# A change to a kernel

A Trainium2 kernel in Tile. Each change is traced through the code before it is run; then its result is given, and at the end why.

## The inputs

From the reference program:

~~~python
D_MODEL = 1024
BATCH = 1
SEQ = 256
DEPTH = 2
GRID_W = 64
CTX_LEN = 256
LN_EPS = 1e-5
HEAD_DIM = 64
N_HEADS_A = D_MODEL // (2 * HEAD_DIM)
V_DIM = 2 * HEAD_DIM
QK_W = N_HEADS_A * 2 * HEAD_DIM
V_W = N_HEADS_A * V_DIM
ATTN_OUT = V_W
ATTN_SCALE = HEAD_DIM ** -0.5
Q_BLOCK = 128
ROPE_BASE = 10000.0
ROPE_AXIS_PAIRS = HEAD_DIM // 4
CHUNK = 128
SGU_GROUPS = 4
SGU_W = D_MODEL // 2
SGU_GC = SGU_W // SGU_GROUPS
AB_IN = 2 * QK_W + V_W + 2 * SGU_W
AB_OUT = ATTN_OUT + SGU_W
AB_SPLITS = [QK_W, 2 * QK_W, 2 * QK_W + V_W, 2 * QK_W + V_W + SGU_W]
POOL_WINDOWS = (2, 4, 8, 16)
N_POOL_GROUPS = len(POOL_WINDOWS)
POOL_W = D_MODEL
POOL_GC = POOL_W // N_POOL_GROUPS
P_HEADS = 8
N_KEYS = 128
N_EXPERTS = N_KEYS * N_KEYS
P_TOPK = 16
D_KEY = 256
D_KEY_HALF = D_KEY // 2
PEER_BLOCK = 128
N_MIXERS = 2
N_MOBA = (DEPTH + 1) // 2
N_GDN = DEPTH // 2
MOBA_HEAD_DIM = 128
MOBA_HEADS = D_MODEL // MOBA_HEAD_DIM
MOBA_WIDTH = MOBA_HEADS * MOBA_HEAD_DIM
MOBA_BLOCK = 256
def setup_inputs(seed=0):
    out = dict(first_inputs(seed))
    for name, value in second_inputs(seed + 1).items():
        if name != "x":
            out[name + "_2"] = value
    return out
def setup_inputs(seed=0):
    import zlib
    import numpy as np
    out = dict(_drawn_inputs(seed))
    spreads = {}
    factors = {'ada_b': 2.736,
     'diff_lam': 5.426,
     'diff_norm_g': 7.489,
     'sgu_ln_g': 8.0,
     'sgu_ln_b': 29.767,
     'sgu_b': 7.094,
     'pool_scale': 4.979,
     'ln_g_2': 11.692,
     'ln_b_2': 12.06,
     'gdn_norm_w_2': 49.764}
    for name, (base, spread) in spreads.items():
        noise = np.random.default_rng([zlib.crc32(name.encode()), seed]).standard_normal(out[name].shape)
        drawn = base * np.exp(spread * noise) if base else spread * noise
        out[name] = __import__('jax').numpy.asarray(drawn.astype(out[name].dtype))
    for name, factor in factors.items():
        out[name] = (out[name] * factor).astype(out[name].dtype)
    return out
~~~

## The kernel

This version passes the check below. Parts that the changes do not touch are left out, as marked.

~~~python
import math
from contextlib import ExitStack
import numpy as np
import concourse.bass as bass
import concourse.tile as tile
from concourse import mybir
from concourse._compat import with_exitstack
from concourse.masks import make_identity
F32 = mybir.dt.float32
F32R = mybir.dt.float32r
I32 = mybir.dt.int32
U32 = mybir.dt.uint32
AF = mybir.ActivationFunctionType
ALU = mybir.AluOpType
AX = mybir.AxisListType
PSUM = bass.MemoryType.PSUM
P = 128
T = 256
NT = 2
D = 1024
KC = 8
ALPHA = 4.0 ** 0.25
LN_EPS = 1e-5
RMS_EPS = 1e-6
L2_EPS = 1e-6
LAM_INIT = 0.8 - 0.6 * math.exp(-0.3 * 0)
NE = 128
TOPK = 16
NPRE = 128
PRE_DVE = 1.6
G_STEP = 0.5
RAW = 4
WARM = (24, 16, 6)
WB = 3
class Net:
    def __init__(self, ctx, tc, a):
        self.ctx, self.tc, self.nc, self.a = ctx, tc, tc.nc, a
        ep = ctx.enter_context
        self.const = ep(tc.tile_pool(name="const", bufs=1))
        self.state = ep(tc.tile_pool(name="state", bufs=1))
        self.stream = ep(tc.tile_pool(name="stream", bufs=1))
        self.small = ep(tc.tile_pool(name="small", bufs=2))
        self.ps = ep(tc.tile_pool(name="ps", bufs=4, space=PSUM))
        self.uid = 0
        nc = self.nc
        self.ident = self.const.tile([P, P], F32, name="ident")
        make_identity(nc, self.ident)
        self.cols = self.const.tile([P, a["cols"].shape[1]], F32, name="cols")
        nc.scalar.dma_start(self.cols, a["cols"])
        self.mhalf = self.const.tile([P, 8], F32, name="mhalf")
        nc.vector.memset(self.mhalf, -0.5)
        self.dram = ep(tc.tile_pool(name="dram", bufs=1, space=bass.MemoryType.DRAM))
# ... lines 53 to 56 left out
        self.held = 0
    def nm(self, s):
        self.uid += 1
        return f"{s}{self.uid}"
    def col(self, key, i=0, n=None):
        o, w = COLS[key]
        n = w if n is None else n
        return self.cols[:, o + i:o + i + n]
    def acc(self):
        return self.ps.tile([P, 512], F32, tag="acc", name=self.nm("acc"))
    def mm(self):
        return self.ps.tile([P, 512], F32, tag="mm", name=self.nm("mm"))
    def raw(self, src, n=1024):
        r = self.stream.tile([P, 1024], F32, tag="raw", name=self.nm("raw"), bufs=RAW)
        self.nc.sync.dma_start(r[:, :n], src)
        return r
    def split_w(self, raw):
        nc = self.nc
        w1 = self.stream.tile([P, 1024], F32R, tag="w1", name=self.nm("w1"), bufs=WB)
        w2 = self.stream.tile([P, 1024], F32R, tag="w2", name=self.nm("w2"), bufs=WB)
        nc.scalar.activation(w1, raw, AF.Copy)
        nc.vector.tensor_tensor(w2, raw, w1.bitcast(F32), op=ALU.subtract)
        return w1, w2
    def weights(self, src):
        if self.pre is not None:
            w, self.pre = self.pre, None
            return w
        if self.held:
            self.held -= 1
            with self.tc.issue_after(self.tail[0]), self.tc.issue_after(self.tail[1]):
                return self.split_w(self.raw(src))
        return self.split_w(self.raw(src))
    def ahead(self, s):
        a = self.a
        src = {1: lambda: a["peer_wq"][0, 0], 2: lambda: a["pool_w_in"][0, 0], 3: lambda: a["peer_wq"][1, 0],
               4: lambda: a["moba_vz"][0, 0], 5: lambda: a["gdn_qkv"][8]}
        if s in src and s <= self.end:
            self.pre = self.split_w(self.raw(src[s]()))
    def split_a(self, pool, src, n, tag, x1=None, x2=None):
        nc = self.nc
        if x1 is None:
            x1 = pool.tile([P, n], F32R, tag=tag + "1", name=self.nm(tag))
            x2 = pool.tile([P, n], F32R, tag=tag + "2", name=self.nm(tag))
        for o in range(0, n, 512):
            s = slice(o, min(o + 512, n))
            nc.scalar.activation(x1[:, s], src[:, s], AF.Copy)
            nc.vector.tensor_tensor(x2[:, s], src[:, s], x1[:, s].bitcast(F32), op=ALU.subtract)
        return x1, x2
    def mm3(self, ps, l, r, start, stop):
        mm = self.nc.tensor.matmul
        mm(ps, l[0], r[0], start=start, stop=False)
        mm(ps, l[0], r[1], start=False, stop=False)
        mm(ps, l[1], r[0], start=False, stop=stop)
    def lin_steps(self, src, nkb, acts, pss):
        nw = self.weights(src[0])
        for kb in range(nkb):
            w, nw = nw, self.weights(src[kb + 1]) if kb + 1 < nkb else None
            for (h, t), ps in zip(acts, pss):
                for k in range(2):
                    kc = kb * 2 + k
                    self.mm3(ps, [x[:, kc, t * P:(t + 1) * P] for x in h], [x[:, k * 512:(k + 1) * 512] for x in w],
                             kc == 0, kc == nkb * 2 - 1)
            yield
    def out_steps(self, s, src, h, order=(0, 1, 2, 3), bank=None):
        pcs = self.pieces(bank or self.acc)
        n = len(order)
        seq = [(nb, i) for lo in range(2) for nb in range(2) for i in (range(n - 2 - nb) if lo == 0 else range(n - 2 - nb, n))]
        ws = {}
        def split(x):
            if x < len(seq):
                nb, i = seq[x]
                ws[x] = self.weights(src[nb, order[i]])
        def product(x, t, nb, c, ps):
            i = seq[x][1]
            w = ws[x]
            for k in range(2):
                kc = order[i] * 2 + k
                self.mm3(ps, [z[:, kc, t * P:(t + 1) * P] for z in h],
                         [z[:, k * 512 + c.start:k * 512 + c.stop] for z in w], i == 0 and k == 0, i == n - 1 and k == 1)
        split(0)
        self.mix_begin()
        for x in range(len(seq) - 2):
            split(x + 1)
            if x == len(seq) - 3:
                split(x + 2)
            for pc in pcs:
                if pc[1] == seq[x][0]:
                    product(x, *pc)
                    if seq[x] == (0, n - 1):
                        self.mix(*pc)
            yield
        x = len(seq) - 2
        self.ahead(s + 1)
        for pc in pcs:
            if pc[1] == 1:
                for y in (x, x + 1):
                    product(y, *pc)
                self.mix(*pc)
        yield
    def out_linear(self, *args):
        for _ in self.out_steps(*args):
            pass
    def lin_nat(self, src, nkb, acts, bank=None):
        pss = [(bank or self.acc)() for _ in acts]
        for _ in self.lin_steps(src, nkb, acts, pss):
            pass
        return pss
    def lin_tr(self, src, h, w=None):
        w = w or self.weights(src)
        ps = self.mm()
        for kc in range(KC):
            self.mm3(ps[:, :T], [x[:, kc * P:(kc + 1) * P] for x in w], [x[:, kc, :] for x in h], kc == 0, kc == KC - 1)
        return ps[:, :T]
    def ada_rows(self, g, late=None):
        nc = self.nc
        ps = self.acc()
        for kc in range(KC):
            if late is not None and kc == KC - 1:
                late()
            for hf in range(2):
                r = self.raw(self.a["ada"][g, kc, hf])
                for jj in range(2):
                    j = hf * 2 + jj
# ... lines 180 to 184 left out
        nc.vector.tensor_tensor(rows, ps, rows, op=ALU.add)
        pt = self.mm()
        for b in range(4):
            nc.tensor.transpose(pt[:, b * P:(b + 1) * P], rows[:, b * P:(b + 1) * P], self.ident)
        nr = 2 if g == 0 else 1
        c = self.const.tile([P, nr, 2, KC], F32, name=self.nm("adac"))
        for r in range(nr):
# ... lines 192 to 195 left out
        if g > 0:
            d = self.dram.tile([4, 512], F32, name=self.nm("adar"))
# ... lines 198 to 202 left out
    def silu_c(self, r):
        nc = self.nc
        x = self.raw(self.a["c_rows"][r:r + 1].to_broadcast([P, D]))
        cb = [self.mm() for _ in range(2)]
        for i in range(2):
            nc.scalar.activation(cb[i], x[:, i * 512:(i + 1) * 512], AF.Silu)
        return cb
    def ada_cols(self, i, cb):
        nc = self.nc
        c = self.const.tile([P, KC], F32, name=self.nm("adac"))
        part = self.small.tile([P, 2, KC], F32, tag="adap", name=self.nm("adap"))
        for k in range(KC):
# ... lines 215 to 218 left out
            if k == KC - 1:
# ... lines 220 to 222 left out
                if i % 3 == 2:
                    d = self.dram.tile([KC, P], F32, name=self.nm("adag"))
# ... lines 225 to 227 left out
    def load_gate(self, s):
        d = self.gates[s]
        self.gate = self.stream.tile([P, D], F32, tag="raw", name=self.nm("gate"), bufs=RAW)
        k = d.shape[0]
        self.nc.sync.dma_start(self.gate.rearrange("p (k c) -> p k c", k=k), d[None].to_broadcast([P, k, D // k]))
    def vec(self, i, r=0):
        return self.vecs[i, r]
    def affine(self, s):
        nc = self.nc
        ab = self.small.tile([P, 2, KC], F32, tag="ab", name=self.nm("ab"))
        g, b = self.col("ln_g", (s - 1) * KC, KC), self.col("ln_b", (s - 1) * KC, KC)
        nc.vector.scalar_tensor_tensor(ab[:, 0], self.vec(3 * s + 1), 1.0, g, op0=ALU.add, op1=ALU.mult)
        nc.vector.scalar_tensor_tensor(ab[:, 1], self.vec(3 * s + 1), 1.0, b, op0=ALU.add, op1=ALU.mult)
        nc.vector.tensor_tensor(ab[:, 1], ab[:, 1], self.vec(3 * s), op=ALU.add)
        return ab
    def rstd(self, var, n, scale, eps):
        nc = self.nc
        v = self.small.tile([P, n], F32, tag=f"rv{n}", name=self.nm("rv"), bufs=3)
        nc.vector.tensor_scalar(v, var, scale, eps, op0=ALU.mult, op1=ALU.add)
        r = self.small.tile([P, n], F32, tag=f"rs{n}", name=self.nm("rs"), bufs=3)
        nc.gpsimd.tensor_tensor(r, v, self.mhalf[:, :n], op=ALU.pow)
        return r
    def new_h(self):
        h1 = self.state.tile([P, KC, T], F32R, tag="h1", name=self.nm("h1"))
        h2 = self.state.tile([P, KC, T], F32R, tag="h2", name=self.nm("h2"))
        return h1, h2
    def pieces(self, bank, halves=True):
        cs = {(0, 0): [(0, 512)], (0, 1): [(0, 512)], (1, 0): [(0, 512)], (1, 1): [(0, 256), (256, 512)] if halves else [(0, 512)]}
        return [(t, nb, slice(*c), (bank if c[0] == 0 else self.mm)()[:, :c[1] - c[0]]) for (t, nb), l in cs.items() for c in l]
    def mix_begin(self):
        self.stat = [(self.small.tile([P, 4, 6], F32, tag="bn", name=self.nm("bn")), []) for _ in range(NT)]
        self.mom = [None, None]
    def mix(self, t, nb, c, y):
        nc = self.nc
        z, (st, n) = self.xs[t], self.stat[t]
        f = slice(nb * 512 + c.start, nb * 512 + c.stop)
        nc.vector.tensor_tensor(y, y, self.gate[:, f], op=ALU.mult)
        nc.vector.scalar_tensor_tensor(z[:, f], z[:, f], ALPHA, y, op0=ALU.mult, op1=ALU.add)
        nc.vector.bn_stats(st[:, len(n)], z[:, f])
        n.append(f)
        if t == 1 and self.mom[0] is not None:
            self.mix_end(0)
        if f.stop == D:
            mv = self.small.tile([P, 2], F32, tag="mv", name=self.nm("mv"))
            nc.vector.bn_aggr(mv, st[:, :len(n)])
            self.mom[t] = mv, self.rstd(mv[:, 1:2], 1, 1.0, LN_EPS)
            if t == 1:
                self.mix_end(1)
    def mix_end(self, t):
# ... lines 277 to 280 left out
        nmr = self.small.tile([P, 1], F32, tag="nmr", name=self.nm("nmr"))
# ... lines 282 to 289 left out
        k = (832, 704)[t]
        c = slice(k, D)
        nc.scalar.activation(z[:, c], z[:, c], AF.Identity, bias=nmr, scale=r)
        nc.gpsimd.tensor_tensor(z[:, c], z[:, c], g[:, c], op=ALU.mult)
        nc.gpsimd.tensor_tensor(z[:, c], z[:, c], b[:, c], op=ALU.add)
        c = slice(0, k)
        nc.vector.scalar_tensor_tensor(z[:, c], z[:, c], mv[:, 0:1], g[:, c], op0=ALU.subtract, op1=ALU.mult)
        nc.vector.scalar_tensor_tensor(z[:, c], z[:, c], r, b[:, c], op0=ALU.mult, op1=ALU.add)
        nc.sync.dma_start(self.a["out"][t], z)
    def keep_warm(self, ps, n):
        for _ in range(n):
            self.tc.keep_in_program_order(self.nc.tensor.matmul(ps, self.ident, self.ident, start=True, stop=True))
    def restart(self, s, pool, h=None):
        nc = self.nc
        self.held = 2 if self.pre is not None else 0
        ab = self.affine(s)
        h = h or self.new_h()
        hf = pool.tile([P, KC * T], F32, tag="b0", name=self.nm("hf")).rearrange("p (k t) -> p k t", k=KC)
        gb = pool.tile([P, 2 * D], F32, tag="b1", name=self.nm("lngb")).rearrange("p (x d) -> p x d", x=2)
        nc.sync.dma_start(gb, self.a["ln_rows"][s - 1:s].to_broadcast([P, 2, D]))
        pts = [self.mm().rearrange("p (k t c) -> p k t c", k=2, t=NT) for _ in range(KC // 2)]
        self.keep_warm(pts[0][:, 0, 0], WARM[s % 2])
        for t in range(NT):
            for q, pt in enumerate(pts):
                for k in range(2):
                    kc = q * 2 + k
                    nc.tensor.transpose(pt[:, k, t], self.xs[t][:, kc * P:(kc + 1) * P], self.ident)
        self.keep_warm(self.acc()[:, :P], WARM[2])
        for q, pt in enumerate(pts):
            kc = q * 2
            i0 = nc.scalar.activation(hf[:, kc], pt[:, 0].rearrange("p t c -> p (t c)"), AF.Identity,
                                 bias=ab[:, 1, kc:kc + 1], scale=ab[:, 0, kc:kc + 1])
            i1 = nc.vector.tensor_scalar(hf[:, kc + 1], pt[:, 1].rearrange("p t c -> p (t c)"),
                                    ab[:, 0, kc + 1:kc + 2], ab[:, 1, kc + 1:kc + 2], op0=ALU.mult, op1=ALU.add)
            for k in ((kc, kc + 1), (kc + 1, kc + 2)) if q == 0 else ((kc, kc + 2),):
                k = slice(*k)
                self.split_a(None, *(z[:, k].rearrange("p k t -> p (k t)") for z in (hf,)), (k.stop - k.start) * T, "",
                             *(z[:, k].rearrange("p k t -> p (k t)") for z in h))
        self.tail = i0.ins, i1.ins
        for t in range(NT):
            x = self.xs[t]
            nc.gpsimd.tensor_tensor(x, x, gb[:, 0], op=ALU.mult)
            nc.gpsimd.tensor_tensor(x, x, gb[:, 1], op=ALU.add)
        return h, hf
    def start(self, pool):
        nc, a = self.nc, self.a
        self.cc = pool.tile([P, KC, 32], F32, name="cc")
        nc.vector.memset(self.cc, 0.0)
        nc.scalar.activation(self.cc[:, :, 0:2], self.col("cvec").rearrange("p (k r) -> p k r", r=2), AF.Silu)
        xin = pool.tile([P, 4, D], F32, tag="V", name="xin")
        self.srcs = [xin[:, 2 * i:2 * i + 2].rearrange("p a (k t) -> p (a k) t", t=T) for i in range(2)]
        self.xs = [self.state.tile([P, D], F32, tag=f"xs{t}", name=self.nm("xs")) for t in range(NT)]
        for _ in self.ada_rows(0, lambda: self.load_in(0, "xT")):
            pass
        h = self.new_h()
        self.modulated_in(0, h)
        return h
    def load_in(self, r, n):
        x = self.srcs[r]
        for o in (0, KC // 2):
            self.nc.sync.dma_start(x[:, o:o + KC // 2], self.a[n][:, o:o + KC // 2])
    def modulated_in(self, r, h):
        sc = self.small.tile([P, KC], F32, tag="sc0", name=self.nm("sc0"))
        self.nc.vector.tensor_scalar(sc, self.vec(1, r), 1.0, None, op0=ALU.add)
        x = self.srcs[r]
        self.modulated(x, x, sc, self.vec(0, r), h)
    def modulated(self, src, f, sc, sh, h):
        nc = self.nc
        for q in range(KC // 2):
            k = 2 * q
            nc.scalar.activation(f[:, k], src[:, k], AF.Identity, bias=sh[:, k:k + 1], scale=sc[:, k:k + 1])
            k = 2 * q + 1
            nc.vector.tensor_scalar(f[:, k], src[:, k], sc[:, k:k + 1], sh[:, k:k + 1], op0=ALU.mult, op1=ALU.add)
            self.split_a(None, *(z[:, 2 * q:2 * q + 2].rearrange("p k t -> p (k t)") if z is not None else None
                                 for z in (f,)), 512, "",
                         *(z[:, 2 * q:2 * q + 2].rearrange("p k t -> p (k t)") for z in h))
    def mixer_ab(self, h, pool, bd):
# ... lines 367 to 369 left out
        hc = tuple(bd.tile([P, KC, T], F32R, name=f"c{i}") for i in range(2))
        ca = [(hc, t) for t in range(NT)]
        rope = pool.tile([P, NT, 2, 64], F32, name="rope")
        nc.sync.dma_start(rope, a["rope"])
        sgu_b = self.col("sgu_b")
        lam4 = pool.tile([P, 4, 64], F32, name="lam4")
        sgu_w = pool.tile([P, 4, P], F32, name="sgu_w")
        sgu_ln = pool.tile([P, 2, 512], F32, name="sgu_ln")
        qT = pool.tile([P, 2, 8, T], F32, name="qT")
        nc.gpsimd.memset(qT[64:128, 0], 0.0)
        nc.gpsimd.memset(qT[0:64, 1], 0.0)
        kT = pool.tile([P, 8, 2 * T], F32, name="kT")
        V = pool.tile([P, 4, D], F32, tag="V", name="V")
        def g4(n):
            return pool.tile([P, D], F32, tag="g4", name=self.nm(n), bufs=6)
        def roped(ps, t, o):
            x = ps.rearrange("p (g u f) -> p g u f", g=8, u=2)
            m = pool.tile([P, 512], F32, tag="rm", name=self.nm("rm"), bufs=2)
            o4, m4 = (z.rearrange("p (g u f) -> p g u f", g=8, u=2) for z in (o, m))
            cs, sn = (rope[:, t, i].rearrange("p (u f) -> p u f", u=2) for i in range(2))
            nc.vector.tensor_tensor(o4, x, cs[:, None].to_broadcast([P, 8, 2, 32]), op=ALU.mult)
            for u in range(2):
                nc.vector.tensor_tensor(m4[:, :, u], x[:, :, 1 - u], sn[:, None, u].to_broadcast([P, 8, 32]), op=ALU.mult)
            nc.gpsimd.tensor_tensor(o, o, m, op=ALU.add)
        def half(x, nb):
            return x[:, nb * 512:nb * 512 + 512]
        qn = [g4("qn") for _ in range(NT)]
        kn = [g4("kn") for _ in range(4)]
        for nb in range(2):
# ... lines 399 to 403 left out
        for t in range(NT):
            nc.sync.dma_start(self.xs[t], a["x"][t])
        nc.sync.dma_start(lam4, a["diff_lam"].to_broadcast([P, 4, 64]))
        nc.sync.dma_start(sgu_w, a["sgu_w"])
        nc.sync.dma_start(sgu_ln, a["sgu_ln"].to_broadcast([P, 2, 512]))
        for nb in range(2):
            for i, ps in enumerate(self.lin_nat(w[2 + nb], 4, xa + ca, self.mm)):
                if i >= 2:
                    nc.scalar.copy(half(kn[i - 2], nb), ps)
                else:
                    roped(ps, i, half(kn[2 + i], nb))
            for i, ps in enumerate(self.lin_nat(w[4 + nb], 4, ca + xa)):
                nc.scalar.copy(V[:, i, nb * 512:nb * 512 + 512], ps)
        def turn_q(nb, t):
            pt = self.mm()
            for j in range(4):
                nc.tensor.transpose(pt[:, j * P:(j + 1) * P], qn[t][:, (4 * nb + j) * P:(4 * nb + j + 1) * P], self.ident)
            for m in range(2):
                r = slice(64 * m, 64 * m + 64)
                nc.scalar.mul(qT[r, m, nb * 4:nb * 4 + 4, t * P:(t + 1) * P], pt.rearrange("p (j t) -> p j t", j=4)[r], 0.125)
        def turn_k(nb, i):
            pt = self.mm()
            for j in range(4):
                nc.tensor.transpose(pt[:, j * P:(j + 1) * P], kn[i][:, (4 * nb + j) * P:(4 * nb + j + 1) * P], self.ident)
            nc.vector.tensor_copy(kT[:, nb * 4:nb * 4 + 4, i * P:(i + 1) * P], pt.rearrange("p (j t) -> p j t", j=4))
        for nb in range(2):
# ... lines 430 to 433 left out
        u = [pool.tile([P, 512], F32, name=f"sgu_u{t}") for t in range(NT)]
        cat = pool.tile([P, 2, 12, T], F32R, name="cat")
        gv = []
        pu, pv = self.lin_nat(w[6], 4, xa), self.lin_nat(w[7], 4, xa)
        for t in range(NT):
            nc.scalar.activation(u[t], pu[t], AF.Gelu_apprx_tanh)
            v = pool.tile([P, 512], F32, tag="rm", name=f"sgu_v{t}", bufs=2)
            nc.scalar.activation(v, pv[t], AF.Gelu_apprx_tanh)
            gv.append(v)
        for t, v in enumerate(gv):
            st = self.small.tile([P, 6], F32, tag="bn1", name=self.nm("bn"))
            nc.vector.bn_stats(st, v)
            mv = self.small.tile([P, 2], F32, tag="mv", name=self.nm("mv"))
# ... lines 447 to 451 left out
        def spatial(t):
            v = gv[t]
            ps = self.acc()
            for g in range(4):
                c = slice(g * P, (g + 1) * P)
                nc.tensor.matmul(ps[:, c], sgu_w[:, g], v[:, c], start=True, stop=True)
            for g in range(4):
                c = slice(g * P, (g + 1) * P)
                nc.vector.scalar_tensor_tensor(u[t][:, c], ps[:, c], sgu_b[:, g:g + 1], u[t][:, c], op0=ALU.add, op1=ALU.mult)
        def to_cat(src, c, scale):
            pt = self.acc()
            for k in range(2):
                for t in range(NT):
                    nc.tensor.transpose(pt[:, k * T + t * P:k * T + (t + 1) * P], src(t, k), self.ident)
            cf = pool.tile([P, 512], F32, tag="rm", name=self.nm("cf"), bufs=2)
            if scale is None:
                nc.scalar.copy(cf, pt)
            else:
                nc.scalar.activation(cf, pt, AF.Identity, scale=scale)
            self.split_a(None, cf, 512, "", *(cat[:, i, c:c + 2].rearrange("p k t -> p (k t)") for i in range(2)))
        lp = pool.tile([P, 2, 64], F32, name="lp")
        nc.vector.tensor_tensor(lp, lam4[:, 0::2], lam4[:, 1::2], op=ALU.mult)
        ls = pool.tile([P, 2], F32, name="ls")
        nc.vector.tensor_reduce(ls, lp, axis=AX.X, op=ALU.add)
        nc.scalar.activation(ls, ls, AF.Exp)
        nlam = pool.tile([P, 1], F32, name="nlam")
        nc.vector.scalar_tensor_tensor(nlam, ls[:, 1:2], -LAM_INIT, ls[:, 0:1], op0=ALU.add, op1=ALU.subtract)
        ng = pool.tile([P, 1], F32, name="ng")
        nc.vector.tensor_scalar(ng, self.col("diff_norm_g"), 1.0 - LAM_INIT, None, op0=ALU.mult)
        o_sb = [g4("o_sb").rearrange("p (h e) -> p h e", h=8) for t in range(NT)]
        def probs(hd, t):
            pr = g4("pr").rearrange("p (m k) -> p m k", m=2)
            z = self.small.tile([P, 2], F32, tag="az", name=self.nm("az"), bufs=3)
            nm = self.small.tile([P, 2], F32, tag="amx", name=self.nm("amx"), bufs=3)
# ... lines 486 to 490 left out
            rz = self.small.tile([P, 2], F32, tag="arz", name=self.nm("arz"), bufs=4)
            f = self.small.tile([P, 1], F32, tag="af", name=self.nm("af"), bufs=3)
# ... lines 493 to 496 left out
        def turned(hd, t, pr, rz):
            pt = self.acc()
            for k in range(4):
                nc.tensor.transpose(pt[:, k * P:(k + 1) * P], pr[:, 0, k * P:(k + 1) * P], self.ident)
            aT = pool.tile([P, 4, P], F32, tag="aT", name=self.nm("aT"), bufs=3)
            nc.scalar.copy(aT.rearrange("p k t -> p (k t)"), pt)
            return hd, t, aT, rz
        def values(hd, t, aT, rz):
            po = self.acc()
            for k in range(4):
                nc.tensor.matmul(po[:, :P], aT[:, k], V[:, k, hd * P:(hd + 1) * P], start=k == 0, stop=k == 3)
            sq = pool.tile([P, P], F32, tag="asq", name=self.nm("asq"))
            ssq = self.small.tile([P, 1], F32, tag="assq", name=self.nm("assq"), bufs=3)
            nc.scalar.activation(sq, po[:, :P], AF.Square, scale=rz[:, 0:1], accum_out=ssq)
            r = self.rstd(ssq, 1, 1.0 / P, LN_EPS)
            nc.vector.tensor_scalar(o_sb[t][:, hd], po[:, :P], rz[:, 0:1], r, op0=ALU.mult, op1=ALU.mult)
        def ada():
            for g in (1, 2):
                yield from self.ada_rows(g)
        ada = ada()
        items = [(hd, t) for hd in range(8) for t in range(NT)]
        s1 = s2 = None
        for i in range(len(items) + 2):
            n1 = probs(*items[i]) if i < len(items) else None
            n2 = turned(*s1) if s1 else None
            if s2:
                values(*s2)
            s1, s2 = n1, n2
            next(ada, None)
            if i in (3, 4):
                spatial(i - 3)
            if i in (6, 7):
                to_cat(lambda t, k: u[t][:, (2 * (i - 6) + k) * P:(2 * (i - 6) + k + 1) * P], 8 + 2 * (i - 6), None)
            if i >= 8 and i % 4 == 0:
                to_cat(lambda t, k, q=(i - 8) // 4: o_sb[t][:, 2 * q + k], (i - 8) // 2, ng)
        for _ in ada:
            pass
        self.load_gate(0)
        ws = a["ab_w_out"]
        to_cat(lambda t, k: o_sb[t][:, 6 + k], 6, ng)
        self.out_linear(0, ws, [cat[:, i] for i in range(2)], (4, 5, 0, 1, 2, 3))
    def peer(self, li, s, pool):
        nc, a, tc = self.nc, self.a, self.tc
        U, Vt = a["peer_u"][li], a["peer_v"][li]
        sel = pool.tile([P, 4, T], F32, name=self.nm("sel"))
        spill = self.dram.tile([NPRE, P, T], F32, name=self.nm("spill"))
        h = self.new_h()
        pre = {"w": [], "next": 0, "done": 0}
        def prep():
            if pre["next"] < NPRE:
                pre["w"].append(self.split_w(self.raw(U[pre["next"]])))
                pre["next"] += 1
        def pre_tile(more=2):
            j = pre["done"]
# ... lines 551 to 557 left out
            for kc in range(KC):
                self.mm3(ps[:, :T], [x[:, kc * P:(kc + 1) * P] for x in w], [x[:, kc, :] for x in h], kc == 0, kc == KC - 1)
            while len(pre["w"]) < more and pre["next"] < NPRE:
                prep()
            ga = pool.tile([P, T], F32, tag="ga", name=self.nm("ga"), bufs=3)
            nc.scalar.activation(ga, ps[:, :T], AF.Gelu_apprx_tanh)
            nc.scalar.dma_start(spill[j], ga)
        with tc.tile_pool(name=self.nm("tk"), bufs=1) as tk:
            self.restart(s, tk, h)
            kept = self.dram.tile([NT, P, D], F32, name=self.nm("kept"))
            keys = tk.tile([P, 16, P], F32, name=self.nm("keys"))
            nc.scalar.dma_start(keys, a["peer_keys"][li])
            vals = [tk.tile([P, 16, TOPK], F32, name=self.nm("vals")) for _ in range(NT)]
            idx = [tk.tile([P, 16, TOPK], U32, name=self.nm("idx")) for _ in range(NT)]
            sc = tk.tile([P, 16, NT, P], F32, name=self.nm("sc"))
            tasks = []
            def scores(hp, qT):
                ps = self.mm()
                for t in range(NT):
                    nc.tensor.matmul(ps[:, t * P:(t + 1) * P], qT[:, t * P:(t + 1) * P], keys[:, hp], start=True, stop=True)
                nc.scalar.copy(sc[:, hp].rearrange("p t k -> p (t k)"), ps[:, :T])
                for t in range(NT):
                    tasks.append((1.3, lambda t=t: self.top16(tk, sc[:, hp, t], vals[t][:, hp], idx[t][:, hp], P)))
            prev = None
            ws = [self.weights(a["peer_wq"][li, hp]) for hp in range(2)]
            for hp in range(16):
                qT = tk.tile([P, T], F32, tag="qT", name=self.nm("qT"), bufs=2)
                nc.scalar.copy(qT, self.lin_tr(None, h, ws.pop(0)))
                if hp < 14:
                    ws.append(self.weights(a["peer_wq"][li, hp + 2]))
                elif hp == 14:
                    prep()
                if hp in (4, 5):
                    tc.keep_in_program_order(nc.scalar.dma_start(kept[hp - 4], self.xs[hp - 4]))
                if prev is not None:
                    scores(*prev)
# ... lines 594 to 607 left out
        with tc.tile_pool(name=self.nm("wp"), bufs=1) as wp:
            W = wp.tile([P, NE, T], F32, name=self.nm("W"))
            with tc.tile_pool(name=self.nm("gb"), bufs=1) as gb:
                G = 2
# ... lines 612 to 614 left out
                for n0 in range(0, T + 2 * G, G):
# ... lines 616 to 619 left out
                    if n0 < T:
                        k = n0 // G % 3
                        hot = (gb if k == 2 else self.state).tile([P, 2, 2 * G, P], F32R, tag=("xs0", "xs1", "hot")[k],
# ... lines 623 to 630 left out
                    if n0 >= 2 * G:
                        m0, hot = prev.pop(0)
                        ps = self.acc()
                        for g in range(G):
                            nc.tensor.matmul(ps[:, g * 256:(g + 1) * 256], hot[:, 0, g], hot[:, 1, 2 * g:2 * g + 2].rearrange("p x j -> p (x j)"),
# ... lines 636 to 639 left out
            with tc.tile_pool(name=self.nm("ds"), bufs=2) as dp:
                def ada_all():
                    cb = self.silu_c(li)
                    for i in range(6 + 6 * li, 12 + 6 * li):
                        yield from self.ada_cols(i, cb)
                ada = ada_all()
                npre = min(pre["done"] + 2, NPRE)
                outs = self.pieces(self.acc, False)
                nxt = {}
                def u_split(j):
                    if npre <= j < NE:
                        nxt[j] = self.split_w(self.raw(U[j]))
                def act(j):
                    ga = pool.tile([P, T], F32, tag="ga", name=self.nm("ga"), bufs=3)
                    if j < npre:
                        nc.sync.dma_start(ga, spill[j])
                    else:
                        w = nxt.pop(j)
                        ps = self.mm()
                        for kc in range(KC):
                            self.mm3(ps[:, :T], [x[:, kc * P:(kc + 1) * P] for x in w], [x[:, kc, :] for x in h],
                                     kc == 0, kc == KC - 1)
                        nc.scalar.activation(ga, ps[:, :T], AF.Gelu_apprx_tanh)
                    return ga
                def weigh(j, ga):
                    nc.vector.tensor_tensor(ga, ga, W[:, j], op=ALU.mult)
                    x1 = dp.tile([P, T], F32R, tag="x1", name=self.nm("x1"))
                    x2 = dp.tile([P, T], F32R, tag="x2", name=self.nm("x2"))
                    self.split_a(None, ga, T, "", x1, x2)
                    return x1, x2
                def vsum(j, x, v, t, nb, c, ps):
                    self.mm3(ps, [z[:, t * P:(t + 1) * P] for z in x],
                             [z[:, nb * 512 + c.start:nb * 512 + c.stop] for z in v], j == 0, j == NE - 1)
# ... lines 673 to 691 left out
                self.xs = [self.state.tile([P, D], F32, tag=f"xs{t}", name=self.nm("xs")) for t in range(NT)]
# ... lines 693 to 701 left out
    def select(self, tk, vals, idx, dst):
        nc = self.nc
        b = {}
        def begin():
            b["fidx"] = tk.tile([P, 16, TOPK], F32, tag="fidx", name=self.nm("fidx"), bufs=2)
            nc.scalar.copy(b["fidx"], idx)
            b["best"] = tk.tile([P, 8, TOPK], F32, tag="best", name=self.nm("best"), bufs=2)
            b["pos"] = tk.tile([P, 8, TOPK], U32, tag="pos", name=self.nm("pos"), bufs=2)
            b["cand"] = tk.tile([P, 8, 16, 16], F32, tag="cand", name=self.nm("cand"))
            pairs(0)
        def pairs(z):
            nc.vector.tensor_tensor(b["cand"][:, 4 * z:4 * z + 4], vals[:, 8 * z:8 * z + 8:2, :, None].to_broadcast([P, 4, 16, 16]),
                                    vals[:, 8 * z + 1:8 * z + 8:2, None, :].to_broadcast([P, 4, 16, 16]), op=ALU.add)
        def top(hd):
            self.top16(tk, b["cand"][:, hd].rearrange("p a b -> p (a b)"), b["best"][:, hd], b["pos"][:, hd], 256)
        def split():
            ab = tk.tile([P, 2, P], U32, tag="abu", name=self.nm("abu"))
            pf = b["pos"].rearrange("p h k -> p (h k)")
            nc.vector.tensor_scalar(ab[:, 0], pf, 4, None, op0=ALU.logical_shift_right)
            nc.vector.tensor_scalar(ab[:, 1], pf, 15, None, op0=ALU.bitwise_and)
            b["abf"] = tk.tile([P, 2, P], F32, tag="abf", name=self.nm("abf"))
            nc.scalar.copy(b["abf"], ab)
            b["ij"] = tk.tile([P, 3, P], F32, tag="ij", name=self.nm("ij"), bufs=2)
            gt = b["ij"][:, 2].rearrange("p (h k) -> p h k", h=8)
            best = b["best"]
            nc.vector.tensor_tensor(gt, best, best[:, :, 0:1].to_broadcast([P, 8, TOPK]), op=ALU.subtract)
            nc.scalar.activation(gt, gt, AF.Exp)
        def gates():
            gt = b["ij"][:, 2].rearrange("p (h k) -> p h k", h=8)
            gs = tk.tile([P, 8], F32, tag="gs", name=self.nm("gs"))
            nc.vector.tensor_reduce(gs, gt, axis=AX.X, op=ALU.add)
            nc.vector.reciprocal(gs, gs)
            nc.vector.tensor_tensor(gt, gt, gs[:, :, None].to_broadcast([P, 8, TOPK]), op=ALU.mult)
        def hot(x, z):
            if z == 0:
                b["oh"] = tk.tile([P, P, 16], F32, tag="oh", name=self.nm("oh"))
            r = slice(64 * z, 64 * z + 64)
            nc.vector.tensor_tensor(b["oh"][:, r], b["abf"][:, x, r, None].to_broadcast([P, 64, 16]),
                                    self.col("iota", 0, 16)[:, None].to_broadcast([P, 64, 16]), op=ALU.is_equal)
        def take(x, z):
            oh = b["oh"][:, 64 * z:64 * z + 64].rearrange("p (h k) c -> p h k c", h=4)
            nc.vector.tensor_tensor(oh, oh, b["fidx"][:, 8 * z + x:8 * z + 8:2, None, :].to_broadcast([P, 4, 16, 16]), op=ALU.mult)
        def total(x, z):
            r = slice(64 * z, 64 * z + 64)
            nc.vector.tensor_reduce(b["ij"][:, x, r], b["oh"][:, r], axis=AX.X, op=ALU.add)
        def turn():
            pt = self.mm()
            for x in range(3):
                nc.tensor.transpose(pt[:, x * P:(x + 1) * P], b["ij"][:, x], self.ident)
            pt = pt[:, :3 * P].rearrange("p (x t) -> p x t", x=3)
            nc.scalar.copy(dst[:, 0:2], pt[:, 0:2])
            g1 = tk.tile([P, P], F32R, tag="g1", name=self.nm("g1"))
            nc.scalar.copy(g1, pt[:, 2])
            nc.vector.tensor_tensor(dst[:, 3], pt[:, 2], g1.bitcast(F32), op=ALU.subtract)
            nc.vector.tensor_copy(dst[:, 2], g1.bitcast(F32))
# ... lines 757 to 761 left out
    def top16(self, pool, src, val, idx, n):
        nc = self.nc
        tmp = pool.tile([P, n], F32, tag=f"tk{n}", name=self.nm("tk"), bufs=2)
        nc.vector.max(val[:, 0:8], src)
        nc.vector.match_replace(tmp, val[:, 0:8], src, -3.0e38)
        nc.vector.max(val[:, 8:16], tmp)
        nc.vector.max_index(idx[:, 0:8], val[:, 0:8], src)
        nc.vector.max_index(idx[:, 8:16], val[:, 8:16], tmp)
    def transposed(self, pool, src, nc_, scale, dst):
        for q in range(nc_ // 2):
            self.transposed_q(pool, src, q, scale, dst)
    def transposed_q(self, pool, src, q, scale, dst, bank=None):
        nc = self.nc
        pt = (bank or self.acc)()
        for k in range(2):
            for t in range(NT):
                nc.tensor.transpose(pt[:, k * T + t * P:k * T + (t + 1) * P], src(t, 2 * q + k), self.ident)
        cf = pool.tile([P, 512], F32, tag="cf", name=self.nm("cf"), bufs=2)
        if scale is None:
            nc.scalar.copy(cf, pt)
        else:
            nc.scalar.activation(cf, pt, AF.Identity, scale=scale)
        self.split_a(None, cf, 512, "", *(d[:, 2 * q:2 * q + 2].rearrange("p k t -> p (k t)") for d in dst))
    def mixer_pool(self, h, pool):
        nc, a = self.nc, self.a
        qg = pool.tile([P, 4, NT, T], F32, name="qg")
        nc.scalar.dma_start(qg, a["pool_q"])
        xa = [(h, t) for t in range(NT)]
        hin = pool.tile([P, NT, D], F32, name="hin")
        m = [pool.tile([P, KC, T], F32R, name=f"pm{i}") for i in range(2)]
        for nb in range(2):
            for t, ps in enumerate(self.lin_nat(a["pool_w_in"][nb], 4, xa)):
                nc.scalar.copy(hin[:, t, nb * 512:nb * 512 + 512], ps)
        for q in range(4):
# ... lines 796 to 800 left out
            cf = pool.tile([P, 512], F32, tag="cf", name=self.nm("cf"), bufs=2)
# ... lines 802 to 805 left out
        for gp in range(2):
            w = self.weights(a["pool_w_grp"][gp])
            for gi in range(2):
# ... lines 809 to 815 left out
                cf = pool.tile([P, 512], F32, tag="cf", name=self.nm("cf"), bufs=2)
# ... lines 817 to 822 left out
    def moba(self, h, pool):
        nc, a = self.nc, self.a
        xa = [(h, t) for t in range(NT)]
        mask = pool.tile([P, 384], F32, name="cmask")
        nc.scalar.dma_start(mask, a["cmask"])
        V = pool.tile([P, NT, D], F32, name="mv")
        Z = pool.tile([P, NT, D], F32, name="mz")
        for nb in range(4):
# ... lines 831 to 833 left out
        o = [pool.tile([P, D], F32, name=f"mo{t}") for t in range(NT)]
        oT = tuple(pool.tile([P, KC, T], F32R, name=f"moT{i}") for i in range(2))
        cols = (slice(0, P), slice(P, 3 * P))
        def split(n):
            return self.weights(a["moba_qk"][n % 2 * 8 + n // 2]) if n < 16 else None
        def scores(hd, qk):
# ... lines 840 to 843 left out
            s = pool.tile([P, 384], F32, tag="ms", name=self.nm("ms"), bufs=3)
            nc.vector.tensor_tensor(s, ps[:, :384], mask, op=ALU.add)
            mx = self.small.tile([P, 2], F32, tag="mmx", name=self.nm("mmx"), bufs=3)
            z = self.small.tile([P, 2], F32, tag="mzz", name=self.nm("mzz"), bufs=3)
# ... lines 848 to 850 left out
            rz = self.small.tile([P, 2], F32, tag="mrz", name=self.nm("mrz"), bufs=4)
            nc.vector.reciprocal(rz, z)
            return hd, s, rz
        def turned(hd, s, rz):
            pt = self.acc()
            for i in range(3):
                nc.tensor.transpose(pt[:, i * P:(i + 1) * P], s[:, i * P:(i + 1) * P], self.ident)
            sT = pool.tile([P, 384], F32, tag="msT", name=self.nm("msT"), bufs=3)
            nc.scalar.copy(sT, pt[:, :384])
            return hd, sT, rz
        def values(hd, sT, rz):
            po = self.acc()
            hs = slice(hd * P, (hd + 1) * P)
            nc.tensor.matmul(po[:, 0:P], sT[:, 0:P], V[:, 0, hs], start=True, stop=True)
            nc.tensor.matmul(po[:, P:2 * P], sT[:, P:2 * P], V[:, 0, hs], start=True, stop=False)
            nc.tensor.matmul(po[:, P:2 * P], sT[:, 2 * P:3 * P], V[:, 1, hs], start=False, stop=True)
            for t in range(NT):
                nc.vector.scalar_tensor_tensor(o[t][:, hs], po[:, t * P:(t + 1) * P], rz[:, t:t + 1], Z[:, t, hs],
                                               op0=ALU.mult, op1=ALU.mult)
        def turn_o(q):
            self.transposed_q(pool, lambda t, k: o[t][:, k * P:(k + 1) * P], q, None, oT)
        ws = [split(0), split(1)]
        stages = {}
        for hd in range(8):
            qk = pool.tile([P, 2, T], F32, tag="mqk", name=self.nm("mqk"), bufs=3)
# ... lines 876 to 903 left out
        for _ in out:
            pass
    def gdn(self, h, hf, pool):
        nc, a, tc = self.nc, self.a, self.tc
        H = 8
        V_, A_, G_ = nc.vector, nc.scalar, nc.gpsimd
        mm_ = nc.tensor.matmul
        def pt_(shape, tag, bufs=1, dt=F32):
            return pool.tile(shape, dt, tag=tag, name=self.nm(tag), bufs=bufs)
# ... lines 913 to 994 left out
        LT = [pt_([P, NT, 4, P], f"LT{i}") for i in range(2)]
        AT = pt_([P, NT, H, 64], "AT")
        X, XT = (pt_([P, NT * D], tg).rearrange("p (t h c) -> p t h c", t=NT, h=H) for tg in ("b1", "XT"))
        vn = pt_([P, 2, H, P], "vn")
        S = pt_([P, H, P], "S")
# ... lines 1000 to 1005 left out
        def kslot(hd):
            return kq[:, hd, :, 0:4:3]
        def qslot(hd):
            return kq[:, hd, :, 1:3]
        seq = [(x, p, i) for p in range(4) for x in range(2) for i in range(2)] + [(2, p, i) for p in range(4) for i in range(2)]
        ws, ready, vs = {}, {}, {}
        def conv_split(n):
            if n < len(seq):
                x, p, i = seq[n]
                ws[n] = self.weights(a["gdn_qkv"][(8, 0, 16)[x] + 2 * p + i])
        def conv_mm(n):
            if n < len(seq):
                ready[n] = self.lin_tr(None, h, ws.pop(n))
# ... lines 1019 to 1034 left out
        def squares(ps, dst):
            for t in range(NT):
                for i in range(2):
                    sq = pt_([P, P], "osq", 2)
                    A_.activation(sq, ps[:, t, i], AF.Square, accum_out=dst[:, t, i:i + 1])
        def bank4():
            return self.acc().rearrange("p (t i c) -> p t i c", t=NT, i=2)
# ... lines 1042 to 1092 left out
        def values(p):
            pv = bank4()
            for t in range(NT):
                for i in range(2):
                    nc.tensor.transpose(pv[:, t, i], vs[2 * p + i][:, t].rearrange("p m c -> p (m c)"), self.ident)
            for t in range(NT):
                for i in range(2):
                    hd = 2 * p + i
                    A_.activation(vb[hd // 4][:, t, hd % 4], pv[:, t, i], AF.Identity, scale=beta[:, t, hd:hd + 1])
# ... lines 1102 to 1104 left out
            def prod(l, r):
                ps = self.mm().rearrange("p (i c) -> p i c", i=4)
                for i in range(4):
                    mm_(ps[:, i], l[:, i], r[:, i], start=True, stop=True)
                return ps
            def turn(t):
                V_.transpose(X[:, t, hs].rearrange("p h c -> p (h c)"), XT[:, t, hs].rearrange("p h c -> p (h c)"))
            def level(lv, t):
                lo = pt_([P, 4, P], "lo", 3)
                G_.tensor_tensor(lo, LT[hq][:, t], lmask[:, lv, None].to_broadcast([P, 4, P]), op=ALU.mult)
                return lo
# ... lines 1116 to 1134 left out
        O = {}
# ... lines 1136 to 1177 left out
        Z = pt_([P, NT * D], "b0").rearrange("p (t d) -> p t d", t=NT)
# ... lines 1179 to 1192 left out
        def zlin(nb):
            pss = [self.acc() for _ in range(NT)]
            for i, _ in enumerate(self.lin_steps(a["gdn_z"][nb], 4, [(h, t) for t in range(NT)], pss)):
                if i == 3:
                    for t in range(NT):
                        A_.activation(Z[:, t, nb * 512:nb * 512 + 512], pss[t], AF.Silu)
                yield
        def run(main, *others):
            due = [0.0] * len(others)
            for _ in main:
                for j, (gen, n) in enumerate(others):
                    due[j] += n
                    while due[j] >= 1:
                        due[j] -= 1
                        next(gen, None)
        def drain(*gens):
            for g_ in gens:
                for _ in g_:
                    pass
        def chain(*gens):
            for g_ in gens:
                yield from g_
# ... lines 1215 to 1251 left out
def tile_net(ctx: ExitStack, tc: tile.TileContext, a: dict, first=0, last=5):
    net = Net(ctx, tc, a)
    net.end = last
    for s in range(first, last + 1):
        if s == first and s > 0:
            net.debug_start(s)
        with tc.tile_pool(name=f"m{s}", bufs=1) as pool:
            if s == 0:
                with tc.tile_pool(name="in0", bufs=1) as ip:
# ... lines 1261 to 1274 left out
def pack_nat(w, kb=2, nb=512):
    k, n = w.shape
    return w.reshape(k // (128 * kb), kb, 128, n // nb, nb).transpose(3, 0, 2, 1, 4).reshape(n // nb, k // (128 * kb), 128, kb * nb)
def pack_tr(w):
    k, n = w.shape
    return w.reshape(k // 128, 128, n // 128, 128).transpose(2, 1, 0, 3).reshape(n // 128, 128, k)
def as_cols(v):
    return np.asarray(v).reshape(-1, 128).T
COL_LIST = [("cvec", 16), ("ada_b", 96), ("ln_g", 48), ("ln_b", 48), ("sgu_b", 4), ("diff_norm_g", 1), ("pool_scale", 8), ("gdn_norm_w", 1),
            ("iota", 128)]
COLS = {}
# ... lines 1286 to 1311 left out
    same = (i[:, None] // 64) == (i[None, :] // 64)
# ... lines 1313 to 1349 left out
    at = np.concatenate([i["ada_w"][1], i["ada_w_2"].transpose(1, 0, 2).reshape(D, 6 * D)], 1).T
# ... lines 1351 to 1380 left out
def kernel(**inputs):
    import concourse.bacc as _bacc
    from concourse.bass_utils import run_bass_kernel_spmd as _run
    arrays = pack(inputs)
    nc = _bacc.Bacc("TRN2", target_bir_lowering=False, num_devices=1)
    a = {k: nc.dram_tensor(k, v.shape, mybir.dt.from_np(v.dtype), kind="ExternalInput").ap() for k, v in arrays.items()}
    a["out"] = nc.dram_tensor("out", (NT, P, D), F32, kind="ExternalOutput").ap()
    with tile.TileContext(nc) as tc:
        tile_net(tc, a)
    r = _run(nc, [arrays], core_ids=[0])
    return r.results[0]["out"].reshape(1, T, D)
~~~

## The check

Each version is built for the chip and then run in the instruction-level simulator with its race detector on. The run must end, and the outputs must be finite and agree with the reference within bounds. A version can fail by a data race, a semaphore race, a deadlock, NaN or inf, wrong values, a read of memory that it has not written, or a refusal by the build. The simulator fills memory that was never written with NaN and refuses most reads of bytes that still belong to an earlier tile. Tile gives a tile its slot at its first write; tiles of one tag take their slots in the order in which the code first writes them, while other ready work may be reordered; a deadlock over slots is found when the kernel is built.

## Change 1, to the kernel above

~~~diff
--- before.py
+++ after.py
@@ -134,11 +134,11 @@
                 self.mm3(ps, [z[:, kc, t * P:(t + 1) * P] for z in h],
                          [z[:, k * 512 + c.start:k * 512 + c.stop] for z in w], i == 0 and k == 0, i == n - 1 and k == 1)
         split(0)
+        split(1)
         self.mix_begin()
+        yield
         for x in range(len(seq) - 2):
-            split(x + 1)
-            if x == len(seq) - 3:
-                split(x + 2)
+            split(x + 2)
             for pc in pcs:
                 if pc[1] == seq[x][0]:
                     product(x, *pc)
@@ -253,7 +253,7 @@
         return h1, h2
     def pieces(self, bank, halves=True):
         cs = {(0, 0): [(0, 512)], (0, 1): [(0, 512)], (1, 0): [(0, 512)], (1, 1): [(0, 256), (256, 512)] if halves else [(0, 512)]}
-        return [(t, nb, slice(*c), (bank if c[0] == 0 else self.mm)()[:, :c[1] - c[0]]) for (t, nb), l in cs.items() for c in l]
+        return [(t, nb, slice(*c), (bank if c[0] == 0 else self.mm if bank == self.acc else self.acc)()[:, :c[1] - c[0]]) for (t, nb), l in cs.items() for c in l]
     def mix_begin(self):
         self.stat = [(self.small.tile([P, 4, 6], F32, tag="bn", name=self.nm("bn")), []) for _ in range(NT)]
         self.mom = [None, None]
@@ -306,7 +306,7 @@
         h = h or self.new_h()
         hf = pool.tile([P, KC * T], F32, tag="b0", name=self.nm("hf")).rearrange("p (k t) -> p k t", k=KC)
         gb = pool.tile([P, 2 * D], F32, tag="b1", name=self.nm("lngb")).rearrange("p (x d) -> p x d", x=2)
-        nc.sync.dma_start(gb, self.a["ln_rows"][s - 1:s].to_broadcast([P, 2, D]))
+        self.tc.keep_in_program_order(nc.sync.dma_start(gb, self.a["ln_rows"][s - 1:s].to_broadcast([P, 2, D])))
         pts = [self.mm().rearrange("p (k t c) -> p k t c", k=2, t=NT) for _ in range(KC // 2)]
         self.keep_warm(pts[0][:, 0, 0], WARM[s % 2])
         for t in range(NT):
@@ -529,12 +529,18 @@
                 to_cat(lambda t, k: u[t][:, (2 * (i - 6) + k) * P:(2 * (i - 6) + k + 1) * P], 8 + 2 * (i - 6), None)
             if i >= 8 and i % 4 == 0:
                 to_cat(lambda t, k, q=(i - 8) // 4: o_sb[t][:, 2 * q + k], (i - 8) // 2, ng)
-        for _ in ada:
+            if i == len(items) - 3:
+                out = self.out_steps(0, a["ab_w_out"], [cat[:, i] for i in range(2)], (4, 5, 0, 1, 2, 3), self.mm)
+                next(out)
+            if i == len(items) - 1:
+                for _ in ada:
+                    pass
+                self.load_gate(0)
+            if i >= len(items) - 1:
+                next(out)
+        to_cat(lambda t, k: o_sb[t][:, 6 + k], 6, ng)
+        for _ in out:
             pass
-        self.load_gate(0)
-        ws = a["ab_w_out"]
-        to_cat(lambda t, k: o_sb[t][:, 6 + k], 6, ng)
-        self.out_linear(0, ws, [cat[:, i] for i in range(2)], (4, 5, 0, 1, 2, 3))
     def peer(self, li, s, pool):
         nc, a, tc = self.nc, self.a, self.tc
         U, Vt = a["peer_u"][li], a["peer_v"][li]
@@ -566,7 +572,7 @@
             self.restart(s, tk, h)
             kept = self.dram.tile([NT, P, D], F32, name=self.nm("kept"))
             keys = tk.tile([P, 16, P], F32, name=self.nm("keys"))
-            nc.scalar.dma_start(keys, a["peer_keys"][li])
+            tc.keep_in_program_order(nc.sync.dma_start(keys, a["peer_keys"][li]))
             vals = [tk.tile([P, 16, TOPK], F32, name=self.nm("vals")) for _ in range(NT)]
             idx = [tk.tile([P, 16, TOPK], U32, name=self.nm("idx")) for _ in range(NT)]
             sc = tk.tile([P, 16, NT, P], F32, name=self.nm("sc"))
~~~

### Trace

1. The diff, hunk by hunk.
   - `out_steps`: adds `split(1)` and a `yield` before the loop. The loop now does `split(x + 2)` each trip. Tags `w1`/`w2` (WB = 3) and `raw` (RAW = 4).
   - `pieces`: the bank for column start 256 becomes `self.mm if bank == self.acc else self.acc`. PSUM tags `acc` and `mm`, four banks each.
   - `restart`: the `gb` load is wrapped in `keep_in_program_order`. Sync queue, tag `b1`.
   - `mixer_ab`: the output projection becomes a generator on `self.mm`, started at i = 13 and advanced at 15, 16 and 17. The `ada` drain and `load_gate(0)` move into i = 15.
   - `peer`: the `keys` load moves from the scalar queue to the sync queue and is kept in order.

2. Weight indices in `out_steps`, with n = 6. `seq` is built as lo=0: (0,0..3), (1,0..2); lo=1: (0,4),(0,5), (1,3),(1,4),(1,5). That is 12 entries.
   - Splits 0 and 1 come before the loop. Trip x = 0 splits 2, trip 5 splits 7, and trip 9 (the last) splits 11.
   - The tail uses y = 10 and 11, which trips 8 and 9 split. Each `ws[x]` is filled before `product(x)`. For n = 4, 8 entries give splits 0 to 7 in the same way.

3. Do three `w1`/`w2` slots suffice? At trip x the live tiles are x, x+1 and x+2. `split(x + 2)` takes the slot of x−1, whose products were written in the previous trip.
   - At the tail, 10 and 11 are live, and `self.ahead(s + 1)` takes the slot of 9, whose products are in trip 9. The peak is three.
   - Between i = 13 and i = 15 the tiles 0 and 1 sit idle. The printed part of `mixer_ab` in that span calls no `weights`; `ada_rows` calls `self.raw` in its printed lines. The slots cover the demand.

4. Which `cat` columns does each product read, and when are they written? The order is (4, 5, 0, 1, 2, 3).
   - i = 15, x = 0: order[0] = 4, so kc 8, 9, written by `to_cat` at i = 6 with c = 8.
   - i = 16, x = 1: kc 10, 11, written at i = 7.
   - i = 17, x = 2: order[2] = 0, so kc 0, 1, written at i = 8.
   - After the loop, x = 3 reads kc 2, 3 (i = 12). x = 4 to 6 reads nb 1 with kc 8 to 11 and 0, 1. x = 7 reads kc 4, 5, written at i = 16. x = 8 reads kc 6, 7, written by `to_cat(... 6 + k], 6, ng)`, which stands before `for _ in out`.
   - x = 9 reads kc 2, 3 and the tail reads kc 4 to 7. Every read follows its write in program order, so Tile's dependency tracking sees a producer for each.

5. `o_sb` for the `to_cat` at i = 16: heads 4 and 5 are items 8 to 11, whose `values` run at i = 10 to 13. Heads 6 and 7 end with items[15], whose `values` runs at i = 17, before the last `to_cat`. Closed.

6. PSUM slots under `mm`. `pieces(self.mm)` makes (0,0), (0,1), (1,0) and (1,1) columns 0–256 in `mm`. Bound methods compare by object and function, so `self.mm == self.acc` is False and columns 256–512 go to `acc`. That is four `mm` and one `acc`.
   - The `tile()` calls happen at i = 13, but slots come at the first write: (0,0) and (1,0) at i = 15, the others at x = 4.
   - Could another `mm` user be caught between? `probs` is partly left out. Its last call is at i = 15, written before `next(out)`. `ada_rows` writes `pt = self.mm()` and is fully drained before that same `next(out)`. At i = 16 and 17 only `turned`, `values` and `to_cat` run, all on `self.acc()`.
   - So no `mm` tile is wanted after the first `out` write until `restart` asks for four `pts`. By then `mix` has been written for every piece, and `mix` needs nothing from `restart`. There is no slot cycle.

7. PSUM slots under `acc`. The piece at columns 256–512 is first written at x = 4, after the last `to_cat`. One `acc` bank stays held, and `keep_warm(self.acc()...)` in `restart` has three others. Closed.

8. Accumulation flags. Start is `i == 0 and k == 0`, once per piece, and stop is `i == n - 1 and k == 1`. The two halves of (1,1) lie in different tiles and therefore different banks. The Trainium skill's PSUM page says a `first_mm` clears written-bits over the whole bank on the quadrants written. Nothing else lives in these banks while a group is open, since each tile is its own bank.

9. Gate and `raw`. `load_gate(0)` reads `self.gates[0]`; its producer in `ada_rows` is partly left out, but the generator is exhausted first at i = 15, as it was exhausted before the load in the old order.
   - The gate takes one `raw` slot until the last `mix`. Splits 2 to 11 and `ahead` cycle through the other three, and each is released by the two ops of `split_w`.
   - The first `mix` is at x = 8, after `self.gate` is set. On the sync queue the gate load waits on `ada` work whose own loads stand earlier, so no loop forms.

10. `mix_begin` now runs at i = 13 in this mixer. Tag `bn` has two slots and two tiles. The sgu statistics use `bn1`. The `mv` tiles in `mix` are made after the sgu ones are consumed. `self.mom` is reset there. Closed.

11. Python scope: `[cat[:, i] for i in range(2)]` has its own `i`. The lambdas over `i` at 6 and 7 are consumed at once. `next(out)` is called four times on a generator with 1 + 10 + 1 yields, so no StopIteration arises.

12. Does the extra yield hurt the other callers (`moba`, the pool mixer, gdn)? Their calls are partly left out. An added yield delays products and leaves two weight tiles live after the first step instead of one. Should one of them keep two split weights of its own live while `out` is already started, three slots would be short. In `moba`, `split(n)` stops at n = 16 and `for _ in out` drains the rest. The printed lines show no such overlap, yet do not exclude it. This remains an unproved risk.

13. The `pieces` change: with `self.acc` the second half still goes to `mm`, as before. In `peer`, `self.pieces(self.acc, False)` has no second half. Closed for every printed call.

14. `gb` and `keys`. `keep_in_program_order` already wraps a `dma_start` (`kept`) and matmuls, so the form is legal. Both loads are plain copies from SP, which the Trainium skill's DMA page lists as hardware-generated.
    - They may wait for space of an earlier pool. That release needs only work and sync loads written earlier, so holding the queue there does not close a cycle.
    - The `keys` reads by `scores` come later in program order and are tracked through the tile. The weight loads behind `keys` are only delayed.

15. Weighing. The riskiest new access is the `mm` bank set opened at i = 15 inside the attention loop. It closes on the `ada` drain and on the last `probs` both standing before the `next(out)` of that trip. The `cat` reads close on step 4. The remaining doubt is the weight-slot overlap in unprinted callers of step 12, which could be a build-time deadlock if present. The forecast is that the version passes.

Verdict before the run: it passes the check (chance of passing: 82 in 100).

### Result

The version passed the check.

## Why change 1 passed

A near version deadlocked:

~~~text
DeadlockException: Deadlock detected!
Tile w1493_2135 (needed by I-2137, InstActivation from kernel.py::77) is waiting for a slot of tag 'w1' of pool 'stream' (bufs=3); all of that tag's slots are held by w1484_2069, w1487_2087, w1490_2111.
Tile mm452_1953 (needed by I-2103, InstMatmult from kernel.py::107) is waiting for a slot of tag 'mm' of pool 'ps' (bufs=4); all of that tag's slots are held by mm448_1949, mm449_1950, mm450_1951, mm451_1952.
Tile raw501_2199 (needed by I-2200, InstDMACopy from kernel.py::71) is waiting for a slot of tag 'raw' of pool 'stream' (bufs=4); all of that tag's slots are held by gate447_1947, raw492_2133, raw495_2157, raw498_2175.
[cut]
~~~

From that version to this one:

~~~diff
--- before.py
+++ after.py
@@ -135,9 +135,9 @@
                          [z[:, k * 512 + c.start:k * 512 + c.stop] for z in w], i == 0 and k == 0, i == n - 1 and k == 1)
         split(0)
+        split(1)
         self.mix_begin()
+        yield
         for x in range(len(seq) - 2):
-            split(x + 1)
-            if x == len(seq) - 3:
-                split(x + 2)
+            split(x + 2)
             for pc in pcs:
                 if pc[1] == seq[x][0]:
@@ -254,5 +254,5 @@
     def pieces(self, bank, halves=True):
         cs = {(0, 0): [(0, 512)], (0, 1): [(0, 512)], (1, 0): [(0, 512)], (1, 1): [(0, 256), (256, 512)] if halves else [(0, 512)]}
-        return [(t, nb, slice(*c), (bank if c[0] == 0 else self.mm)()[:, :c[1] - c[0]]) for (t, nb), l in cs.items() for c in l]
+        return [(t, nb, slice(*c), (bank if c[0] == 0 else self.mm if bank == self.acc else self.acc)()[:, :c[1] - c[0]]) for (t, nb), l in cs.items() for c in l]
     def mix_begin(self):
         self.stat = [(self.small.tile([P, 4, 6], F32, tag="bn", name=self.nm("bn")), []) for _ in range(NT)]
@@ -530,9 +530,11 @@
             if i >= 8 and i % 4 == 0:
                 to_cat(lambda t, k, q=(i - 8) // 4: o_sb[t][:, 2 * q + k], (i - 8) // 2, ng)
+            if i == len(items) - 3:
+                out = self.out_steps(0, a["ab_w_out"], [cat[:, i] for i in range(2)], (4, 5, 0, 1, 2, 3), self.mm)
+                next(out)
             if i == len(items) - 1:
                 for _ in ada:
                     pass
                 self.load_gate(0)
-                out = self.out_steps(0, a["ab_w_out"], [cat[:, i] for i in range(2)], (4, 5, 0, 1, 2, 3), self.mm)
             if i >= len(items) - 1:
                 next(out)
~~~

The risky point is the PSUM tag `mm`, which has four slots (`bufs=4`). `out_steps` is called with `self.mm`, and `pieces` makes five tiles, because (1, 1) is split at column 256.

The near version had `(bank if c[0] == 0 else self.mm)`, so all five were `mm` tiles. Its message shows it: `mm452_1953`, needed by the matmul I-2103, waits while `mm448_1949` to `mm451_1952` hold every slot. By the code, the fifth tile is first written at x = 4, where nb turns to 1. The earliest holders are read by `mix` only at `seq[x] == (0, n - 1)`, which is x = 8, and the products of x = 7 and x = 8 that must come before it need weights for which no `w1` slot comes free: by the code the three slots are held by the weights of x = 4 to 6, which products into the fifth tile still need. The `w1` wait in the message is a link of that cycle, and the `raw` wait is likely downstream of it: `raw492_2133`, `raw495_2157` and `raw498_2175` wait for the two ops of `split_w`, which need `w1` slots, and `gate447_1947` waits for `mix`.

This version has `else self.mm if bank == self.acc else self.acc`. `bank` is `self.mm`, so the fifth tile goes to `acc` and `mm` holds exactly four. It is first written at x = 4, after the last `to_cat`.

The deciding rule is the slot count of a tag against tiles live together; it comes from the code and is confirmed by the message.

The trace in hindsight. Step 6 decided it: it counted "four `mm` and one `acc`" and found no other `mm` user between i = 15 and `restart`; step 7 closed the `acc` side. The recounts hold: 12 entries in `seq`, 12 yields, four `next(out)` calls, first `mix` at x = 8, three weight tiles live at the peak.

Step 12 left open whether callers in left-out lines would run short of weight slots; the pass settles that for this build. Steps 6 (`probs`), 9 (`ada_rows`) and 10 (the consumers of the sgu `mv`) rested partly on left-out lines. The pass shows no deadlock there, and settles nothing about a chip run (not run).

To carry over. When a set of PSUM tiles held through a whole accumulation is moved to another tag, count every tile of the set, including those from a fallback branch, against that tag's slots, up to the instruction that frees the first one.
